# A change to a kernel

A Trainium2 kernel in Tile. Each change is traced through the code before it is run; then its result is given, and at the end why.

## The inputs

From the reference program:

~~~python
D_MODEL = 1024
BATCH = 1
SEQ = 2048
DEPTH = 1
MLSTM_HEADS = 4
MLSTM_WIDTH = 768
MLSTM_HD = MLSTM_WIDTH // MLSTM_HEADS
MLSTM_CONV = 4
GLA_HEADS = 4
GLA_WIDTH = 768
GLA_KEY_WIDTH = GLA_WIDTH // 2
GLA_DK = GLA_KEY_WIDTH // GLA_HEADS
GLA_DV = GLA_WIDTH // GLA_HEADS
GLA_GATE_RANK = 16
GLA_GATE_TAU = 16.0
S5_WIDTH = 512
S5_GROUP = 16
S5_GROUPS = S5_WIDTH // S5_GROUP
S5_STATE = 64
DT_MIN = 1e-3
DT_MAX = 1e-1
CHUNK = 64
EPS = 1e-6
IN_SIZES = (MLSTM_WIDTH, MLSTM_WIDTH, MLSTM_WIDTH, MLSTM_WIDTH, MLSTM_HEADS, MLSTM_HEADS, MLSTM_WIDTH,
            GLA_KEY_WIDTH, GLA_KEY_WIDTH, GLA_WIDTH, GLA_GATE_RANK, GLA_WIDTH,
            S5_WIDTH, S5_WIDTH,
            3 * D_MODEL)
IN_WIDTH = sum(IN_SIZES)
kernel_name = 'hybrid_mlstm_gla_s5_gated_block'
~~~

The reference program's inputs, by name, type and shape:

~~~text
x: float32 [1, 2048, 1024]
norm_w: float32 [1, 1024]
w_in: float32 [1, 1024, 10264]
mlstm_conv: float32 [1, 4, 1536]
mlstm_gate_b: float32 [1, 2, 4]
mlstm_norm: float32 [1, 768]
gla_w_alpha: float32 [1, 16, 384]
gla_b_alpha: float32 [1, 384]
gla_norm: float32 [1, 768]
s5_lam_re: float32 [1, 32, 64]
s5_lam_im: float32 [1, 32, 64]
s5_log_dt: float32 [1, 32]
s5_B_re: float32 [1, 32, 64, 16]
s5_B_im: float32 [1, 32, 64, 16]
s5_C_re: float32 [1, 32, 16, 64]
s5_C_im: float32 [1, 32, 16, 64]
s5_D: float32 [1, 512]
s5_w_glu: float32 [1, 512, 512]
w_branch_mlstm: float32 [1, 768, 1024]
w_branch_gla: float32 [1, 768, 1024]
w_branch_s5: float32 [1, 512, 1024]
w_out: float32 [1, 1024, 1024]
final_norm: float32 [1024]
~~~

## The kernel

This version passes the check below. Parts that the changes do not touch are left out, as marked.

~~~python
import math
from contextlib import ExitStack
import concourse.bass as bass
import concourse.tile as tile
from concourse import mybir
from concourse._compat import with_exitstack
F32 = mybir.dt.float32
F32R = mybir.dt.float32r
U32 = mybir.dt.uint32
AF = mybir.ActivationFunctionType
ALU = mybir.AluOpType
PSUM = bass.MemoryType.PSUM
DRAM = bass.MemoryType.DRAM
S = 2048
DM = 1024
TB = 512
NB = S // TB
CH = 128
NC = TB // CH
KD = DM // 128
EPS = 1e-6
LEVELS = (64, 32, 16, 8, 4, 2, 1)
CU, CZ = 0, 512
BV = (1024, 1432)
BQ, BK = 1816, 2200
BZ = (2584, 2968)
MA = (3352, 5272)
HP = (((0, 0, 96, 0), (1, 96, 32, 0)),
      ((1, 0, 32, 32), (1, 32, 32, 64), (2, 64, 64, 0)),
      ((2, 0, 32, 64), (3, 32, 32, 0), (3, 64, 32, 32), (3, 96, 32, 64)))
GT = 7192
SC = 0.25 * 192 ** -0.5
T8 = 8
NJ = S // T8
JB = TB // T8
GB = 4
GM = 2
B4 = 5
WB = 3
RB = 4
T2 = 5
YL = 6
T2B = 16
GBF = 6
VB = 6
LAG = (0, 1, 2)
MAGIC = 12582912.0
@with_exitstack
def hybrid_kernel(ctx: ExitStack, tc: tile.TileContext, a):
    nc = tc.nc
    x, w_in, out = a["x"], a["w_in"], a["out"]
    const = ctx.enter_context(tc.tile_pool(name="const", bufs=1))
    dram = ctx.enter_context(tc.tile_pool(name="dram", bufs=1, space=DRAM))
    hn_p = ctx.enter_context(tc.tile_pool(name="hn", bufs=KD))
    w_p = ctx.enter_context(tc.tile_pool(name="w", bufs=2))
    psd = ctx.enter_context(tc.tile_pool(name="psd", bufs=4, space=PSUM))
    psm = ctx.enter_context(tc.tile_pool(name="psm", bufs=4, space=PSUM))
    def ld(name, shape, src=None, dt=F32):
        t = const.tile(shape, dt, name=name)
        nc.sync.dma_start(out=t, in_=a[name] if src is None else src)
        return t
    ident = ld("ident", [128, 128])
    sgn = ld("sgn", [128, 1])
    mhalf = const.tile([128, 8], F32, name="mhalf")
    nc.gpsimd.memset(mhalf, -0.5)
    hnd = dram.tile([NB, KD, 128, 2, TB], F32, name="hnd")
    y_a = dram.tile([NB, 128, 16, TB], F32, name="y_a")
    u_d = dram.tile([T8, 32, 16, NJ], F32, name="u_d")
    y_d = dram.tile([T8, 32, 16, NJ], F32, name="y_d")
    m_d = dram.tile([NB, 4, TB], F32, name="m_d")
    z_d = dram.tile([NB, 4, 128, TB], F32, name="z_d")
    def split(hi, lo, src):
        nc.scalar.copy(out=hi, in_=src)
        nc.vector.tensor_tensor(out=lo, in0=src, in1=hi.bitcast(F32), op=ALU.subtract)
    pool_lo = [False]
    def wload(src, k, n):
        raw = w_p.tile([128, 512], F32, tag="raw", name="raw", bufs=RB)
        nc.sync.dma_start(out=raw[:, 0:n], in_=src(k))
        hi = w_p.tile([128, 512], F32R, tag="whi", name="whi", bufs=WB)
        lo = w_p.tile([128, 512], F32R, tag="wlo", name="wlo", bufs=WB)
        if pool_lo[0] and k % 2:
            nc.scalar.copy(out=hi[:, 0:n], in_=raw[:, 0:n])
            nc.gpsimd.tensor_tensor(out=lo[:, 0:n], in0=raw[:, 0:n], in1=hi[:, 0:n].bitcast(F32), op=ALU.subtract)
        else:
            split(hi[:, 0:n], lo[:, 0:n], raw[:, 0:n])
        return hi, lo
    def dense_fm(src, nk, n, tiles, rhs, evict):
        ps = []
        for m in range(len(tiles)):
            p = psd.tile([128, 512], F32, tag="d", name="d")
            ps.append(p)
        for k in range(nk):
            hi, lo = wload(src, k, n)
            rh, rl = rhs(k)
            for m, (o, mm) in enumerate(tiles):
                nc.tensor.matmul(ps[m][0:mm, :], lhsT=hi[:, o:o + mm], rhs=rh, start=(k == 0), stop=False)
                nc.tensor.matmul(ps[m][0:mm, :], lhsT=hi[:, o:o + mm], rhs=rl, start=False, stop=False)
                nc.tensor.matmul(ps[m][0:mm, :], lhsT=lo[:, o:o + mm], rhs=rh, start=False, stop=(k == nk - 1))
        for m in range(len(tiles)):
            evict(m, ps[m])
    def dense_tm(src, nk, n, lhs, evict):
        ps = []
        for c in range(NC):
            p = psd.tile([128, 512], F32, tag="d", name="d")
            ps.append(p)
        for k in range(nk):
            hi, lo = wload(src, k, n)
            lh, ll = lhs(k)
            for c in range(NC):
                cs = slice(c * CH, (c + 1) * CH)
                nc.tensor.matmul(ps[c][:, 0:n], lhsT=lh[:, cs], rhs=hi[:, 0:n], start=(k == 0), stop=False)
                nc.tensor.matmul(ps[c][:, 0:n], lhsT=lh[:, cs], rhs=lo[:, 0:n], start=False, stop=False)
                nc.tensor.matmul(ps[c][:, 0:n], lhsT=ll[:, cs], rhs=hi[:, 0:n], start=False, stop=(k == nk - 1))
        for c in range(NC):
            evict(c, ps[c])
    def win(off, n):
        return lambda k: w_in[k * 128:(k + 1) * 128, off:off + n]
    def full(n):
        return [(i * 128, 128) for i in range(n // 128)]
    def rsqrt(dst, src, n, pool, scale):
        v = pool.tile([128, 8], F32, tag="rsq", name="rsq", bufs=4)
        nc.vector.tensor_scalar(out=v[:, 0:n], in0=src, scalar1=scale, scalar2=EPS, op0=ALU.mult, op1=ALU.add)
        nc.gpsimd.tensor_tensor(out=dst, in0=v[:, 0:n], in1=mhalf[:, 0:n], op=ALU.pow)
    mat_d = dram.tile([32 // GB, 128, GB, 3, 128], F32, name="mat_d")
    cs_d = dram.tile([32 // GB, 128, GB, 2, NJ], F32, name="cs_d")
    rho = const.tile([128, 32], F32, name="rho")
    s5_cm = tc.tile_pool(name="s5", bufs=1, side="right")
    s5 = s5_cm.__enter__()
    hn = {}
    def hn_rhs(k):
        return hn[k][:, 0, :], hn[k][:, 1, :]
    with tc.tile_pool(name="pre", bufs=2) as pre:
        nwb = pre.tile([128, DM], F32, name="nwb", bufs=1)
        nc.sync.dma_start(out=nwb, in_=a["norm_w"].partition_broadcast(128))
        hns = {}
        def norm(b):
            hb = {}
            for k in range(KD):
                t = (pre if b % 2 else hn_p).tile([128, 2, TB], F32R, tag="hn", name="hn", bufs=KD)
                hb[k] = t
            hns[b] = hb
            for c in range(NC):
                r0 = b * TB + c * CH
                xt = pre.tile([128, DM], F32, tag="xt", name="xt")
                nc.sync.dma_start(out=xt, in_=x[r0:r0 + CH, :])
                xn = pre.tile([128, DM], F32, tag="xn", name="xn")
                ss = pre.tile([128, 1], F32, tag="ss", name="ss")
                nc.scalar.activation(out=xn, in_=xt, func=AF.Square, accum_out=ss)
                rs = pre.tile([128, 1], F32, tag="rs", name="rs")
                rsqrt(rs, ss, 1, pre, 1.0 / DM)
                nc.vector.scalar_tensor_tensor(out=xn, in0=xt, scalar=rs, in1=nwb, op0=ALU.mult, op1=ALU.mult)
                for g in range(2):
                    pt = psm.tile([128, 4, 128], F32, tag="m", name="pt")
                    for i in range(4):
                        k = g * 4 + i
                        nc.tensor.transpose(pt[:, i, :], xn[:, k * 128:(k + 1) * 128], ident)
                    for i in range(4):
                        k = g * 4 + i
                        split(hb[k][:, 0, c * CH:(c + 1) * CH], hb[k][:, 1, c * CH:(c + 1) * CH], pt[:, i, :])
        def spill(b):
            for k in range(KD):
                nc.sync.dma_start(out=hnd[b, k], in_=hns[b][k].bitcast(F32))
        def proj_c(b):
            hb = hns[b]
            def rhs(k):
                return hb[k][:, 0, :], hb[k][:, 1, :]
            def ev_u(m, ps):
                us = pre.tile([128, T8, JB], F32, tag="us", name="us")
                nc.scalar.copy(out=us, in_=ps.rearrange("p (j s) -> p s j", s=T8))
                nc.sync.dma_start(
                    out=u_d[:, 8 * m:8 * m + 8, :, b * JB:(b + 1) * JB].rearrange("s g h j -> (g h) s j"), in_=us)
            def ev_z(m, ps):
                th = pre.tile([128, TB], F32, tag="th", name="th")
                nc.scalar.activation(out=th, in_=ps, func=AF.Tanh, scale=0.5)
                zt = pre.tile([128, TB], F32, tag="zt", name="zt")
                nc.vector.scalar_tensor_tensor(out=zt, in0=th, scalar=1.0, in1=ps, op0=ALU.add, op1=ALU.mult)
                nc.sync.dma_start(out=z_d[b, m], in_=zt)
            dense_fm(win(CU, 512), KD, 512, full(512), rhs, ev_u)
            dense_fm(win(CZ, 512), KD, 512, full(512), rhs, ev_z)
        norm(NB - 1)
        s5t = s5_setup(nc, a, s5, rho, sgn)
        for b in range(NB - 1, -1, -1):
            if b:
                norm(b - 1)
# ... lines 185 to 187 left out
            for q in ((3 - b) * 2, (3 - b) * 2 + 1):
                s5_mats(nc, a, s5, s5t, psm, ident, mat_d, cs_d, q)
        hn.update(hns[0])
    s5_cm.__exit__(None, None, None)
    tl = ctx.enter_context(tc.tile_pool(name="tl", bufs=2, side="right"))
    mx = ctx.enter_context(tc.tile_pool(name="mx", bufs=2))
    gmask = const.tile([128, 7, 64], mybir.dt.uint8, name="gmask")
    gm32 = mx.tile([128, 7, 64], F32, tag="gE", name="gm32", bufs=2)
# ... lines 196 to 198 left out
    ones = const.tile([128, 1], F32, name="ones")
# ... lines 200 to 202 left out
    nwb2 = ld("nwb", [128, 6])
    nc.vector.tensor_scalar(out=nwa, in0=nwa, scalar1=0.25, scalar2=None, op0=ALU.mult)
    nc.vector.tensor_scalar(out=nwb2, in0=nwb2, scalar1=0.5, scalar2=None, op0=ALU.mult)
    gb = const.tile([128, 2], F32, name="gb")
    for r in (32, 64):
        nc.sync.dma_start(out=gb[r:r + 4, :], in_=a["gate_b"])
    walpha = const.tile([128, 4, 96], F32, name="walpha")
    nc.gpsimd.memset(walpha, 0.0)
    nc.sync.dma_start(out=walpha[0:16], in_=a["w_alpha"])
    balpha = const.tile([128, 4], F32, name="balpha")
    nc.sync.dma_start(out=balpha[0:96, :], in_=a["b_alpha"])
    dskip = ld("s5_D", [128, 4])
    cst = const.tile([128, 2, 3, 193], F32, name="cst")
    nc.gpsimd.memset(cst, 0.0)
    gst = const.tile([128, 4, 192], F32, name="gst")
    nc.gpsimd.memset(gst, 0.0)
    hist = const.tile([128, 12, 3], F32, name="hist")
    nc.gpsimd.memset(hist, 0.0)
    gat = const.tile([128, TB], F32, name="gat")
    mcar = const.tile([128, 1], F32, name="mcar")
    nc.gpsimd.memset(mcar, 0.0)
    def logsig(dst, src, bias):
        t = mx.tile([128, TB + 3], F32, tag="t2k", name="ls", bufs=T2)
        v = t[0:dst.shape[0], 0:TB]
        nc.scalar.activation(out=v, in_=src, func=AF.Abs, bias=bias)
        nc.scalar.activation(out=v, in_=v, func=AF.Exp, scale=-1.0)
        nc.scalar.activation(out=v, in_=v, func=AF.Ln, bias=1.0)
        nc.vector.tensor_scalar(out=dst, in0=src, scalar1=bias, scalar2=0.0, op0=ALU.add, op1=ALU.min)
        nc.vector.tensor_tensor(out=dst, in0=dst, in1=v, op=ALU.subtract)
    def cumsum(dst, src):
        n = src.shape[0]
        for c in range(NC):
            cs = slice(c * CH, (c + 1) * CH)
            nc.vector.tensor_tensor_scan(out=dst[:, cs], data0=ones[0:n, 0:1].to_broadcast([n, CH]), data1=src[:, cs],
                                         initial=0.0, op0=ALU.mult, op1=ALU.add)
    def silu2(dst, src):
        t = mx.tile([128, TB + 3], F32, tag="t2k", name="th", bufs=T2)
        v = t[:, 0:src.shape[-1]]
        nc.scalar.activation(out=v, in_=src, func=AF.Tanh, scale=0.5)
        nc.vector.scalar_tensor_tensor(out=dst, in0=v, scalar=1.0, in1=src, op0=ALU.add, op1=ALU.mult)
    def emit_y(b, k0, c, y, nw, nw0):
        pt = psm.tile([128, 3, 128], F32, tag="m", name="pty")
        for i in range(3):
            nc.tensor.transpose(pt[:, i, :], y[:, i * 128:(i + 1) * 128], ident)
        ys = mx.tile([128, 3, CH], F32, tag="ys", name="ys")
        for i in range(3):
            nc.scalar.activation(out=ys[:, i, :], in_=pt[:, i, :], func=AF.Copy, scale=nw[:, nw0 + i:nw0 + i + 1])
        nc.sync.dma_start(out=y_a[b, :, k0 + nw0:k0 + nw0 + 3, c * CH:(c + 1) * CH], in_=ys)
    def gla_in(b, gates):
        vts = {}
        tk = mx.tile([128, TB + 3], F32, tag="t2k", name="tkg", bufs=T2)
        tkg = tk[:, 0:TB].rearrange("p (c t) -> p c t", c=NC)
        nc.gpsimd.memset(tkg, 0.0)
        def ev_v(p):
            vt = vts[p] = []
            def ev(c, ps):
                t = mx.tile([128, 2, 193], F32, tag="v", name="v", bufs=VB)
                nc.scalar.copy(out=t[:, :, 0:192], in_=ps[:, 0:384].rearrange("p (h d) -> p h d", h=2))
                vt.append(t)
                if p == 0:
                    nc.vector.tensor_copy(out=tkg[:, c, 0:16], in_=ps[:, 384:400])
                    nc.vector.tensor_copy(out=tkg[:, c, 32:96].rearrange("p (q r) -> p q r", q=2)[:, :, 0:4],
                                          in_=ps[:, 400:408].rearrange("p (q r) -> p q r", q=2))
            return ev
        dense_tm(win(BV[0], 408), KD, 408, hn_rhs, ev_v(0))
        pt = psm.tile([128, NC, 128], F32, tag="m", name="ptk")
        for c in range(NC):
            nc.tensor.transpose(pt[:, c, :], tkg[:, c, :], ident)
        nc.vector.tensor_copy(out=gat, in_=pt.rearrange("p c t -> p (c t)"))
        qk = {}
        for p in range(2):
            for nm in "qk":
                t = mx.tile([128, 2, TB], F32, tag="b4", name="g" + nm, bufs=B4)
                qk[nm, p] = t
        def ev_qk(nm):
            def ev(m, ps):
                for h, r0, n, d0 in HP[m]:
                    o = qk[nm, h // 2][d0:d0 + n, h % 2, :]
                    if nm == "q":
                        nc.scalar.copy(out=o, in_=ps[r0:r0 + n, :])
                    else:
                        nc.scalar.activation(out=o, in_=ps[r0:r0 + n, :], func=AF.Copy, scale=96 ** -0.5)
            return ev
        dense_fm(win(BQ, 384), KD, 384, full(384), hn_rhs, ev_qk("q"))
        dense_fm(win(BK, 384), KD, 384, full(384), hn_rhs, ev_qk("k"))
        bs = []
        for p in range(2):
            lt = mx.tile([128, 2, TB], F32, tag="b4", name="glt", bufs=B4)
            ls = mx.tile([128, 2, TB], F32, tag="gE", name="gls", bufs=2)
            for j in range(2):
                h = 2 * p + j
                pa = psm.tile([128, TB], F32, tag="m", name="pa")
                nc.tensor.matmul(pa[0:96, :], lhsT=walpha[:, h, :], rhs=gat, start=True, stop=True)
                nc.scalar.activation(out=ls[0:96, j, :], in_=pa[0:96, :], func=AF.Abs, bias=balpha[0:96, h:h + 1])
                nc.vector.tensor_scalar(out=lt[0:96, j, :], in0=pa[0:96, :], scalar1=balpha[0:96, h:h + 1], scalar2=0.0,
                                        op0=ALU.add, op1=ALU.min)
            nc.scalar.activation(out=ls[0:96], in_=ls[0:96], func=AF.Exp, scale=-1.0)
            nc.scalar.activation(out=ls[0:96], in_=ls[0:96], func=AF.Ln, bias=1.0)
            nc.gpsimd.tensor_tensor(out=lt[0:96], in0=lt[0:96], in1=ls[0:96], op=ALU.subtract)
            b2 = mx.tile([128, 2, TB], F32, tag="gb2", name="gb2", bufs=2)
            for j in range(2):
                cumsum(b2[0:96, j, :], lt[0:96, j, :])
            bs.append(b2)
        return vts, qk, bs, ev_v
    def gla_pair(b, p, g_in):
        vts, qk, bs, ev_v = g_in
        if p:
            dense_tm(win(BV[1], 384), KD, 384, hn_rhs, ev_v(1))
        q2, k2, b2, vt = qk["q", p], qk["k", p], bs[p], vts[p]
        gt = []
        def ev_g(c, ps):
            t = mx.tile([128, 384], F32, tag="g", name="g", bufs=GBF)
            silu2(t, ps[:, 0:384])
            gt.append(t)
        dense_tm(win(BZ[p], 384), KD, 384, hn_rhs, ev_g)
        A = mx.tile([128, 2, TB], F32, tag="gA", name="gA", bufs=1)
        def level(E, l, h):
            P = psm.tile([128, 2 * NC, 64], F32, tag="m", name="P")
            for j in range(2):
                for c in range(NC):
                    Ec = E[0:96, j, c * CH:(c + 1) * CH]
                    nc.tensor.matmul(P[:, j * NC + c, :], lhsT=Ec, rhs=Ec.rearrange("p (n m) -> p n m", m=2 * h)[:, :, h:2 * h],
                                     start=True, stop=True)
            n = CH // (2 * h)
            nc.vector.copy_predicated(A.rearrange("p j (c n m) -> p (j c) n m", n=n, m=2 * h)[:, :, :, h:2 * h],
                                      gmask[:, l, :].rearrange("p (n m) -> p n m", m=h).unsqueeze(1).to_broadcast([128, 2 * NC, n, h]),
                                      P.rearrange("p c (n m) -> p c n m", m=h))
        qk2 = mx.tile([128, 2, TB], F32, tag="gE", name="qk2", bufs=2)
        nc.gpsimd.tensor_tensor(out=qk2[0:96], in0=q2[0:96], in1=k2[0:96], op=ALU.mult)
        dg = psm.tile([128, 2 * NC, 1], F32, tag="m", name="dg")
        for j in range(2):
            for c in range(NC):
                nc.tensor.matmul(dg[:, j * NC + c, :], lhsT=qk2[0:96, j, c * CH:(c + 1) * CH], rhs=ones[0:96, 0:1], start=True, stop=True)
        ds = mx.tile([128, 2 * NC, 1], F32, tag="ds", name="ds")
        nc.vector.tensor_copy(out=ds, in_=dg)
        nc.gpsimd.tensor_tensor(out=A.rearrange("p j (c t) -> p (j c) t", t=CH), in0=ident.unsqueeze(1).to_broadcast([128, 2 * NC, CH]),
                                in1=ds.to_broadcast([128, 2 * NC, CH]), op=ALU.mult)
        for l, h in enumerate(LEVELS):
            E = mx.tile([128, 2, TB], F32, tag="gE", name="gE", bufs=2)
            def vw(t):
                return t[0:96, :, :].rearrange("p a (n m) -> p (a n) m", m=2 * h)
            e, bb, qq, kk = vw(E), vw(b2), vw(q2), vw(k2)
            n = TB // h
# ... lines 346 to 352 left out
        qe = mx.tile([128, 2, TB], F32, tag="gE", name="gqe", bufs=2)
        nc.scalar.activation(out=qe[0:96], in_=b2[0:96], func=AF.Exp, scale=1.0 / 16)
        el = mx.tile([128, 2, NC], F32, tag="el", name="el")
# ... lines 356 to 358 left out
        kl = mx.tile([128, 2, TB], F32, tag="gE", name="gkl", bufs=2)
# ... lines 360 to 364 left out
        for c in range(NC):
            cs = slice(c * CH, (c + 1) * CH)
            hb = psm.tile([128, 2, 192], F32, tag="m", name="hb")
            for j in range(2):
                h = 2 * p + j
                nc.tensor.matmul(hb[:, j, :], lhsT=A[:, j, cs], rhs=vt[c][:, j, 0:192], start=True, stop=False)
                nc.tensor.matmul(hb[:, j, :], lhsT=qe[0:96, j, cs], rhs=gst[0:96, h, :], start=False, stop=True)
            pk = psm.tile([128, 2, 96], F32, tag="m", name="pk")
            for j in range(2):
                nc.tensor.transpose(pk[:, j, :], kl[0:96, j, cs], ident[0:96, 0:96])
            kt = mx.tile([128, 2, 96], F32, tag="wt", name="gkt")
            nc.scalar.copy(out=kt, in_=pk)
            su = psm.tile([128, 2, 192], F32, tag="m", name="su")
# ... lines 378 to 383 left out
            y = mx.tile([128, 384], F32, tag="y", name="y")
            ss = mx.tile([128, 2], F32, tag="ss", name="ss", bufs=4)
# ... lines 386 to 388 left out
            rs = mx.tile([128, 2], F32, tag="rs", name="rs", bufs=4)
# ... lines 390 to 395 left out
    def mlstm_gates(b):
        def cv(ap):
            return ap.rearrange("p (c t) -> p c t", c=NC)
        g1 = mx.tile([128, TB + 1], F32, tag="gE", name="g1", bufs=2)
        lf, bc, t2, mt = g1[0:4, 0:TB], g1[32:36, 0:TB], g1[64:68, 0:TB], g1[96:100, :]
        af, ai = gat[32:36, :], gat[64:68, :]
        u, M = gat[0:4, :], bc
        logsig(lf, af, gb[32:36, 1:2])
        nc.vector.tensor_scalar(out=ai, in0=ai, scalar1=gb[64:68, 0:1], scalar2=None, op0=ALU.add)
        cumsum(bc, lf)
        nc.vector.tensor_copy(out=mt[:, 0:1], in_=mcar[0:4, :])
        nc.vector.tensor_tensor_scan(out=mt[:, 1:TB + 1], data0=lf, data1=ai, initial=mcar[0:4, 0:1], op0=ALU.add, op1=ALU.max)
        nc.vector.tensor_copy(out=mcar[0:4, :], in_=mt[:, TB:TB + 1])
        nc.vector.tensor_tensor(out=u, in0=ai, in1=bc, op=ALU.subtract)
        nc.vector.tensor_tensor(out=M, in0=mt[:, 1:TB + 1], in1=bc, op=ALU.subtract)
        nc.sync.dma_start(out=m_d[b], in_=M)
        mp = cv(mt[:, 0:TB])[:, :, 0:1].to_broadcast([4, NC, CH])
        nc.vector.tensor_tensor(out=cv(t2), in0=mp, in1=cv(M), op=ALU.subtract)
        nc.scalar.activation(out=gat[32:36, :], in_=t2, func=AF.Exp)
        nc.scalar.activation(out=gat[64:68, :], in_=mt[:, 1:TB + 1], func=AF.Exp, scale=-1.0)
        ml = cv(M)[:, :, CH - 1:CH].to_broadcast([4, NC, CH])
        nc.vector.tensor_tensor(out=cv(lf), in0=cv(u), in1=ml, op=ALU.subtract)
        nc.scalar.activation(out=gat[96:100, :], in_=lf, func=AF.Exp)
        pt = psm.tile([128, NC, 128], F32, tag="m", name="ptg")
        for c in range(NC):
            nc.tensor.transpose(pt[:, c, :], gat[:, c * CH:(c + 1) * CH], ident)
        tg = mx.tile([128, NC, 4, 4], F32, tag="tg", name="tg")
        nc.vector.tensor_copy(out=tg, in_=pt.rearrange("p c (q r) -> p c q r", q=4)[:, :, :, 0:4])
        pw = psm.tile([128, NC, 4], F32, tag="m", name="pw")
        nc.tensor.matmul(pw, lhsT=ident[:, 127:128].to_broadcast([128, 128]), rhs=tg[:, :, 1, :], start=True, stop=True)
        wp = mx.tile([128, NC, 4], F32, tag="wp", name="wp")
        nc.vector.tensor_copy(out=wp, in_=pw)
        return tg, wp
    def mlstm_pair(b, p, gates):
        ma, mb, mc = (mx.tile([128, 2, TB], F32, tag="b4", name="m" + i, bufs=B4) for i in "abc")
# ... lines 431 to 433 left out
        def ev_conv(isk):
            def ev(m, ps):
                t = (6 if isk else 0) + 3 * p + m
                raw = mx.tile([128, TB + 3], F32, tag="t2k", name="craw", bufs=T2)
                nc.vector.tensor_copy(out=raw[:, 0:3], in_=hist[:, t, :])
                nc.scalar.copy(out=raw[:, 3:TB + 3], in_=ps)
                nc.vector.tensor_copy(out=hist[:, t, :], in_=raw[:, TB:TB + 3])
                at = mx.tile([128, TB + 3], F32, tag="t2k", name="cacc", bufs=T2)
                acc = at[:, 0:TB]
                nc.vector.tensor_scalar(out=acc, in0=raw[:, 0:TB], scalar1=convw[:, t, 0:1], scalar2=None, op0=ALU.mult)
                for i in range(1, 4):
                    nc.vector.scalar_tensor_tensor(out=acc, in0=raw[:, i:TB + i], scalar=convw[:, t, i:i + 1], in1=acc,
                                                   op0=ALU.mult, op1=ALU.add)
                silu2(k3[m] if isk else q3[m], acc)
            return ev
        o0 = MA[p]
        dense_fm(win(o0, 384), KD, 384, full(384), hn_rhs, ev_conv(False))
        dense_fm(win(o0 + 384, 384), KD, 384, full(384), hn_rhs, ev_conv(True))
        vt, gt = [], []
        def ev_v(c, ps):
            t = mx.tile([128, 2, 193], F32, tag="v", name="v", bufs=VB)
            nc.scalar.copy(out=t[:, :, 0:192], in_=ps[:, 0:384].rearrange("p (h d) -> p h d", h=2))
            nc.gpsimd.memset(t[:, :, 192:193], 1.0)
            vt.append(t)
        def ev_z(c, ps):
            t = mx.tile([128, 384], F32, tag="g", name="g", bufs=GBF)
            silu2(t, ps[:, 0:384])
            gt.append(t)
        def ev_o(c, ps):
            t = mx.tile([128, TB + 3], F32, tag="t2k", name="tho", bufs=T2)
            nc.scalar.activation(out=t[:, 0:384], in_=ps[:, 0:384], func=AF.Tanh, scale=0.5)
            nc.vector.scalar_tensor_tensor(out=gt[c], in0=t[:, 0:384], scalar=1.0, in1=gt[c], op0=ALU.add, op1=ALU.mult)
        dense_tm(win(o0 + 768, 384), KD, 384, hn_rhs, ev_v)
        dense_tm(win(o0 + 1536, 384), KD, 384, hn_rhs, ev_z)
        dense_tm(win(o0 + 1152, 384), KD, 384, hn_rhs, ev_o)
        tg, wp = gates["tg"]
        h0 = 2 * p
        Mm = mx.tile([128, 2, TB], F32, tag="gA", name="Mm", bufs=1)
        nc.sync.dma_start(out=Mm, in_=m_d[b, h0:h0 + 2, :].partition_broadcast(128))
        Mv = Mm.rearrange("p j (c t) -> p (j c) t", c=NC)
        nc.gpsimd.tensor_tensor(out=Mv, in0=Mv, in1=tmask.unsqueeze(1).to_broadcast([128, 2 * NC, CH]), op=ALU.add)
        wp1 = mx.tile([128, NC], F32, tag="wp1", name="wp1")
        nc.vector.tensor_copy(out=wp1[0:64, :], in_=wp[0:64, :, h0])
        nc.vector.tensor_copy(out=wp1[64:128, :], in_=wp[64:128, :, h0 + 1])
        C = cst[:, p]
        for c in range(NC):
# ... lines 480 to 482 left out
            for j in range(2):
                t = psm.tile([128, CH + 193], F32, tag="m", name="sp")
                si.append(t)
                for i, (r0, r1, kk) in enumerate(parts[j]):
                    nc.tensor.matmul(t[:, 0:CH], lhsT=k3[kk][r0:r1, cs], rhs=q3[kk][r0:r1, cs], start=(i == 0), stop=(i == 1))
            wt = mx.tile([128, 2, CH], F32, tag="wt", name="wt")
            for j in range(2):
                nc.scalar.activation(out=wt[:, j, :], in_=Mm[:, j, cs], func=AF.Exp, scale=-1.0,
                                     bias=tg[:, c, 0, h0 + j:h0 + j + 1])
                nc.vector.scalar_tensor_tensor(out=wt[:, j, :], in0=si[j][:, 0:CH], scalar=SC, in1=wt[:, j, :],
                                               op0=ALU.mult, op1=ALU.mult)
            ni = psm.tile([128, 2, 193], F32, tag="m", name="ni")
            for j in range(2):
                nc.tensor.matmul(ni[:, j, :], lhsT=wt[:, j, :], rhs=v[:, j, :], start=True, stop=True)
            for j in range(2):
                for i, (r0, r1, kk) in enumerate(parts[j]):
                    nc.tensor.matmul(si[j][:, CH:CH + 193], lhsT=q3[kk][r0:r1, cs], rhs=C[r0:r1, kk, :], start=(i == 0), stop=(i == 1))
            num = mx.tile([128, 2, 193], F32, tag="num", name="num")
            for j in range(2):
                nc.scalar.activation(out=num[:, j, :], in_=si[j][:, CH:CH + 193], func=AF.Copy, scale=tg[:, c, 1, h0 + j:h0 + j + 1])
            nc.vector.tensor_tensor(out=num, in0=ni, in1=num, op=ALU.add)
            pk = psm.tile([128, 384], F32, tag="m", name="pkm")
            for i in range(3):
                nc.tensor.transpose(pk[:, i * 128:(i + 1) * 128], k3[i][:, cs], ident)
            kt = mx.tile([128, 384], F32, tag="mkt", name="mkt")
            for j in range(2):
                js = slice(j * 192, (j + 1) * 192)
                nc.vector.tensor_scalar(out=kt[:, js], in0=pk[:, js], scalar1=tg[:, c, 3, h0 + j:h0 + j + 1], scalar2=SC,
                                        op0=ALU.mult, op1=ALU.mult)
            sa = psm.tile([128, 2, 193], F32, tag="m", name="sa")
            nc.tensor.matmul(sa[:, 0, :], lhsT=kt[:, 0:128], rhs=v[:, 0, :], start=True, stop=True)
            nc.tensor.matmul(sa[:, 1, :], lhsT=kt[:, 256:384], rhs=v[:, 1, :], start=True, stop=True)
            sb = psm.tile([128, 193], F32, tag="m", name="sb")
            nc.tensor.matmul(sb[0:64, :], lhsT=kt[:, 128:192], rhs=v[:, 0, :], start=True, stop=True)
            nc.tensor.matmul(sb[64:128, :], lhsT=kt[:, 192:256], rhs=v[:, 1, :], start=True, stop=True)
            for i, sc, src in ((0, wp[:, c, h0:h0 + 1], sa[:, 0, :]), (1, wp1[:, c:c + 1], sb),
                               (2, wp[:, c, h0 + 1:h0 + 2], sa[:, 1, :])):
                nc.vector.scalar_tensor_tensor(out=C[:, i, :], in0=C[:, i, :], scalar=sc, in1=src, op0=ALU.mult, op1=ALU.add)
            sm = mx.tile([128, 8, 2], F32, tag="sm", name="sm", bufs=4)
# ... lines 522 to 525 left out
            bs = mx.tile([128, 2, 6], F32, tag="bs", name="bs", bufs=4)
            mv = mx.tile([128, 2, 2], F32, tag="mv", name="mv", bufs=4)
# ... lines 528 to 535 left out
            y = mx.tile([128, 384], F32, tag="y", name="y")
# ... lines 537 to 541 left out
    def gate(bi, f):
        sg = []
        def ev(m, ps):
            t = tl.tile([128, TB], F32, tag="t2", name="sg", bufs=T2B)
            nc.scalar.activation(out=t, in_=ps, func=AF.Tanh, scale=0.5)
            sg.append(t)
        dense_fm(win(GT + bi * DM + f * 512, 512), KD, 512, full(512), hn_rhs, ev)
        return sg
    def branch(b, acc, bi, f, sg, yl):
        nk, k0, wb = ((6, 0, a["w_ba"]), (6, 6, a["w_bb"]), (4, 12, a["w_bc"]))[bi]
        def y_rhs(k):
            if k not in yl:
                raw = w_p.tile([128, 512], F32, tag="raw", name="yraw", bufs=RB)
                nc.sync.dma_start(out=raw, in_=y_a[b, :, k0 + k])
                t = tl.tile([128, 2, TB], F32R, tag="yl", name="yl", bufs=YL)
                nc.scalar.copy(out=t[:, 0, :], in_=raw)
                nc.gpsimd.tensor_tensor(out=t[:, 1, :], in0=raw, in1=t[:, 0, :].bitcast(F32), op=ALU.subtract)
                yl[k] = t
            return yl[k][:, 0, :], yl[k][:, 1, :]
        def ev(m, ps):
            nc.vector.scalar_tensor_tensor(out=sg[m], in0=sg[m], scalar=1.0, in1=ps, op0=ALU.add, op1=ALU.mult)
            i = 4 * f + m
            if i not in acc:
                acc[i] = sg[m]
            else:
                nc.gpsimd.tensor_tensor(out=acc[i], in0=acc[i], in1=sg[m], op=ALU.add)
        dense_fm(lambda k: wb[k * 128:(k + 1) * 128, f * 512:(f + 1) * 512], nk, 512, full(512), y_rhs, ev)
    def tail(b, mg):
        fnb = mx.tile([128, DM], F32, tag="gE", name="fnb", bufs=2)
        nc.sync.dma_start(out=fnb, in_=a["final_norm"].partition_broadcast(128))
        ot = {}
        def m_lhs(k):
            t = tl.tile([128, 2, TB], F32R, tag="yl", name="mgs", bufs=YL)
            nc.scalar.activation(out=t[:, 0, :], in_=mg[k], func=AF.Copy, scale=0.5)
            nc.vector.scalar_tensor_tensor(out=t[:, 1, :], in0=mg[k], scalar=0.5, in1=t[:, 0, :].bitcast(F32),
                                           op0=ALU.mult, op1=ALU.subtract)
            return t[:, 0, :], t[:, 1, :]
        ss = tl.tile([128, NC, 2], F32, tag="oss", name="oss")
        for f in range(2):
            def ev_o(c, ps):
                r0 = b * TB + c * CH
                t = tl.tile([128, TB], F32, tag="t2", name="ot", bufs=T2B)
                xr = mx.tile([128, TB + 3], F32, tag="t2k", name="xr", bufs=T2)[:, 0:TB]
                nc.sync.dma_start(out=xr, in_=x[r0:r0 + CH, f * 512:(f + 1) * 512])
                nc.vector.tensor_tensor(out=t, in0=ps, in1=xr, op=ALU.add)
                nc.scalar.activation(out=xr, in_=t, func=AF.Square, accum_out=ss[:, c, f:f + 1])
                ot[c, f] = t
                if f == 1:
                    s1 = tl.tile([128, 2], F32, tag="s1", name="s1", bufs=4)
                    nc.vector.tensor_tensor(out=s1[:, 0:1], in0=ss[:, c, 0:1], in1=ss[:, c, 1:2], op=ALU.add)
                    rsqrt(s1[:, 1:2], s1[:, 0:1], 1, tl, 1.0 / DM)
                    for ff in range(2):
                        nc.vector.scalar_tensor_tensor(out=ot[c, ff], in0=ot[c, ff], scalar=s1[:, 1:2],
                                                       in1=fnb[:, ff * 512:(ff + 1) * 512], op0=ALU.mult, op1=ALU.mult)
                        nc.sync.dma_start(out=out[r0:r0 + CH, ff * 512:(ff + 1) * 512], in_=ot[c, ff])
            dense_tm(lambda k: a["w_out"][k * 128:(k + 1) * 128, f * 512:(f + 1) * 512], KD, 512,
                     m_lhs, ev_o)
    nq = 32 // GM
    s5q = [s5_main(nc, a, mx, s5t, psm, mat_d, cs_d, u_d, y_d, q) for q in range(nq)]
    def s5_steps(i0, i1):
        for i in range(i0, i1):
            for st in (2, 1, 0):
                if 0 <= i - LAG[st] < nq:
                    next(s5q[i - LAG[st]])
    for b in range(NB):
        if b:
            hn.clear()
            for k in range(KD):
                t = hn_p.tile([128, 2, TB], F32R, tag="hn", name="hn")
                nc.sync.dma_start(out=t.bitcast(F32), in_=hnd[b, k])
                hn[k] = t
        gates = {}
        gi = gla_in(b, gates)
        gla_pair(b, 0, gi)
        gla_pair(b, 1, gi)
        gates["tg"] = mlstm_gates(b)
        mlstm_pair(b, 0, gates)
        mlstm_pair(b, 1, gates)
        acc = {}
        n5 = nq + LAG[2]
        for i, bi in enumerate((1, 0, 2)):
            sg = [gate(bi, f) for f in range(2)]
            if bi == (2 if b == 0 else 0):
                c_final(nc, a, mx, tl, b, dskip, u_d, y_d, z_d, y_a, dense_fm, split, full)
            yl = {}
            for f in range(2):
                branch(b, acc, bi, f, sg[f], yl)
                if b == 0 and bi < 2:
                    j = 2 * i + f
                    s5_steps(j * n5 // 4, (j + 1) * n5 // 4)
        tail(b, acc)
def s5_setup(nc, a, s5, rho, sgn):
    lre = s5.tile([128, 32], F32, name="lre")
    lim = s5.tile([128, 32], F32, name="lim")
    ldt = s5.tile([128, 32], F32, name="ldt")
    nc.sync.dma_start(out=lre, in_=a["lam_re"])
    nc.sync.dma_start(out=lim, in_=a["lam_im"])
    nc.sync.dma_start(out=ldt, in_=a["log_dt"].partition_broadcast(128))
    V = nc.vector
    n_t = [0]
    def new():
        n_t[0] += 1
        t = s5.tile([128, 32], F32, name=f"s5c{n_t[0]}", tag=f"s5c{n_t[0]}")
        return t
    def tt(x, y, op):
        t = new()
        V.tensor_tensor(out=t, in0=x, in1=y, op=op)
        return t
    def ts(x, s1, op0, s2=None, op1=None, t=None):
        t = new() if t is None else t
        if s2 is None:
            V.tensor_scalar(out=t, in0=x, scalar1=s1, scalar2=None, op0=op0)
        else:
            V.tensor_scalar(out=t, in0=x, scalar1=s1, scalar2=s2, op0=op0, op1=op1)
        return t
    M, A_, SB = ALU.mult, ALU.add, ALU.subtract
    lr = ts(lre, -1e-4, ALU.min)
# ... lines 659 to 725 left out
def s5_mats(nc, a, s5, t, psm, ident, mat_d, cs_d, q):
    G = nc.gpsimd
    V = nc.vector
    M, A_, SB = ALU.mult, ALU.add, ALU.subtract
    gs = slice(q * GB, (q + 1) * GB)
    def bc(ap, shape):
        for _ in range(len(shape) - 2):
            ap = ap.unsqueeze(len(ap.shape))
        return ap.to_broadcast(shape)
    raw = s5.tile([128, 4, GB, 16], F32, tag="raw5", name="raw5")
    nc.sync.dma_start(out=raw[:, 0:2], in_=a["s5_B"][:, :, gs, :])
    nc.sync.dma_start(out=raw[:, 2:4], in_=a["s5_C"][:, :, gs, :])
    P = s5.tile([128, GB, 2, T8 + 1, 16], F32, tag="P5", name="P5")
    W = s5.tile([128, GB, 2, T8, 16], F32, tag="W5", name="W5")
    ma = s5.tile([128, GB, 2, 16], F32, tag="ma5", name="ma5")
    mb = s5.tile([128, GB, 2, 16], F32, tag="mb5", name="mb5")
# ... lines 742 to 744 left out
    def step(dst, src, re, im):
        sh = [128, GB, 2, 16]
        G.tensor_tensor(out=ma, in0=src, in1=bc(t[re][:, gs], sh), op=M)
        G.tensor_tensor(out=mb, in0=src, in1=bc(t[im][:, gs], sh), op=M)
        G.tensor_tensor(out=dst[:, :, 0, :], in0=ma[:, :, 0, :], in1=mb[:, :, 1, :], op=A_)
        G.tensor_tensor(out=dst[:, :, 1, :], in0=ma[:, :, 1, :], in1=mb[:, :, 0, :], op=SB)
# ... lines 751 to 755 left out
    CS = s5.tile([128, GB, 2, NJ], F32, tag="CS5", name="CS5")
    tm = s5.tile([128, 2, GB, 2, NJ // 2], F32, tag="tm5", name="tm5")
# ... lines 758 to 760 left out
    en = s5.tile([128, GB, 2], F32, tag="en5", name="en5")
    e2 = s5.tile([128, GB, 2], F32, tag="e25", name="e25")
# ... lines 763 to 775 left out
    mt = s5.tile([128, GB, 3, 128], F32, tag="mt5", name="mt5")
    pt = psm.tile([128, GB, 128], F32, tag="m", name="pt5")
    for g in range(GB):
        nc.tensor.transpose(pt[:, g, :], W[:, g, 0].rearrange("p s h -> p (s h)"), ident)
    nc.scalar.copy(out=mt[:, :, 0, :], in_=pt)
    pk = psm.tile([128, GB, 128], F32, tag="m", name="pk5")
    for g in range(GB):
        nc.tensor.matmul(pk[0:16, g, :], lhsT=W[:, g, 0, T8 - 1, :], rhs=P[:, g, 0, 0:T8, :], start=True, stop=True)
    ka = s5.tile([16, GB, 128], F32, tag="ka5", name="ka5")
    nc.scalar.copy(out=ka, in_=pk[0:16])
    nc.scalar.copy(out=mt[:, :, 1, :], in_=P[:, :, 0, 1:T8 + 1, :].rearrange("p g t h -> p g (t h)"))
# ... lines 787 to 790 left out
def s5_main(nc, a, mx, t, psm, mat_d, cs_d, u_d, y_d, q):
    V = nc.vector
    M, A_, SB = ALU.mult, ALU.add, ALU.subtract
    qq, g0 = divmod(q * GM, GB)
    def half(t, i):
        return t[:, i, :].rearrange("p (g j) -> p g j", g=GM)
    mt = {}
    for g in range(GM):
        mt[g] = mx.tile([128, 3, 128], F32, tag="g", name="mt", bufs=GBF)
        nc.sync.dma_start(out=mt[g], in_=mat_d[qq, :, g0 + g])
    CS = mx.tile([128, GM, 2, NJ], F32, tag="b4", name="CS", bufs=B4)
    nc.sync.dma_start(out=CS, in_=cs_d[qq, :, g0:g0 + GM])
    uz = mx.tile([128, 2, GM * NJ], F32, tag=("gb2", "gE")[q % 2], name="uz5", bufs=2)
# ... lines 804 to 807 left out
    def rot(o, sw, src_ps, src, sign):
        nc.scalar.dma_start(out=sw[0:64], in_=src[64:128])
        nc.scalar.dma_start(out=sw[64:128], in_=src[0:64])
        nc.gpsimd.tensor_tensor(out=sw, in0=sw, in1=si, op=M)
        V.tensor_tensor(out=o, in0=src_ps, in1=co, op=M)
        V.tensor_tensor(out=o, in0=o, in1=sw, op=sign)
    yield
    zp = psm.tile([128, GM, NJ], F32, tag="m", name="zp")
    for g in range(GM):
        nc.tensor.matmul(zp[:, g, :], lhsT=mt[g][:, 0, :], rhs=ut[:, g, :], start=True, stop=True)
    nc.scalar.copy(out=zs, in_=zp)
    ra = mx.tile([128, 2, GM * NJ], F32, tag=("gA", "b4", "b4")[q % 3], name="ra5", bufs=(1, B4, B4)[q % 3])
    sw, sc = half(ra, 0), half(ra, 1)
# ... lines 821 to 827 left out
    yp = psm.tile([128, GM, NJ], F32, tag="m", name="yp")
    for g in range(GM):
        nc.tensor.matmul(yp[:, g, :], lhsT=mt[g][:, 2, :], rhs=ut[:, g, :], start=True, stop=False)
        nc.tensor.matmul(yp[:, g, 1:NJ], lhsT=mt[g][:, 1, :], rhs=xs[:, g, 0:NJ - 1], start=False, stop=True)
    t4 = mx.tile([128, TB + 3], F32, tag="t2k", name="y5", bufs=T2)
    yt = t4[:, 0:TB].rearrange("p (g j) -> p g j", g=GM)
    nc.scalar.copy(out=yt, in_=yp)
    for g in range(GM):
        nc.sync.dma_start(out=y_d[:, q * GM + g], in_=yt[:, g, :])
    yield
def c_final(nc, a, mx, tl, b, dskip, u_d, y_d, z_d, y_a, dense_fm, split, full):
    V = nc.vector
    yg, yr = {}, {}
    js = slice(b * JB, (b + 1) * JB)
    def tmp(name):
        t = mx.tile([128, TB + 3], F32, tag="t2k", name=name, bufs=T2)
        return t[:, 0:TB]
    for i in range(4):
        yt = tmp("yt").rearrange("p (s j) -> p s j", s=T8)
        ut = tmp("ut").rearrange("p (s j) -> p s j", s=T8)
        nc.sync.dma_start(out=yt, in_=y_d[:, 8 * i:8 * i + 8, :, js].rearrange("s g h j -> (g h) s j"))
        nc.sync.dma_start(out=ut, in_=u_d[:, 8 * i:8 * i + 8, :, js].rearrange("s g h j -> (g h) s j"))
        V.scalar_tensor_tensor(out=yt, in0=ut, scalar=dskip[:, i:i + 1], in1=yt, op0=ALU.mult, op1=ALU.add)
        nc.scalar.activation(out=ut, in_=yt, func=AF.Square)
        V.tensor_scalar(out=ut, in0=ut, scalar1=0.044715, scalar2=1.0, op0=ALU.mult, op1=ALU.add)
        V.tensor_tensor(out=ut, in0=ut, in1=yt, op=ALU.mult)
        nc.scalar.activation(out=ut, in_=ut, func=AF.Tanh, scale=math.sqrt(2.0 / math.pi))
        if i % 2 == 0:
            g2 = mx.tile([128, 2, TB], F32, tag="gb2", name="yg", bufs=2)
        g = g2[:, i % 2, :]
        V.scalar_tensor_tensor(out=g.rearrange("p (j s) -> p s j", s=T8), in0=ut, scalar=1.0, in1=yt, op0=ALU.add, op1=ALU.mult)
        r = tl.tile([128, 2, TB], F32R, tag="yl", name="yr", bufs=YL)
        split(r[:, 0, :], r[:, 1, :], g)
        yg[i], yr[i] = g, r
    def ev(m, ps):
        th = tmp("thc")
        nc.scalar.activation(out=th, in_=ps, func=AF.Tanh, scale=0.25)
        V.scalar_tensor_tensor(out=th, in0=th, scalar=1.0, in1=yg[m], op0=ALU.add, op1=ALU.mult)
        zt = tmp("ztc")
        nc.sync.dma_start(out=zt, in_=z_d[b, m])
        V.scalar_tensor_tensor(out=th, in0=th, scalar=0.125, in1=zt, op0=ALU.mult, op1=ALU.mult)
        nc.sync.dma_start(out=y_a[b, :, 12 + m], in_=th)
    dense_fm(lambda k: a["w_glu"][k * 128:(k + 1) * 128, :], 4, 512, full(512), lambda k: (yr[k][:, 0, :], yr[k][:, 1, :]), ev)
_INS = ['x', 'norm_w', 'w_in', 'mlstm_conv', 'mlstm_gate_b', 'mlstm_norm', 'gla_w_alpha', 'gla_b_alpha',
        'gla_norm', 's5_lam_re', 's5_lam_im', 's5_log_dt', 's5_B_re', 's5_B_im', 's5_C_re', 's5_C_im', 's5_D',
        's5_w_glu', 'w_branch_mlstm', 'w_branch_gla', 'w_branch_s5', 'w_out', 'final_norm']
_OUTS = [((1, 2048, 1024), 'float32')]
def _layout(inp):
    import numpy as np
    g = {n: np.asarray(inp[n])[0] if n != 'final_norm' else np.asarray(inp[n]) for n in _INS}
    w = g['w_in']
    cols = [w[:, 6168:7192]]
# ... lines 880 to 892 left out
    def dup(t):
        return np.concatenate([t, t], axis=0)
    d['lam_re'] = dup(g['s5_lam_re'].T)
    d['lam_im'] = dup(g['s5_lam_im'].T)
    d['log_dt'] = g['s5_log_dt']
    br, bi = g['s5_B_re'].transpose(1, 0, 2), g['s5_B_im'].transpose(1, 0, 2)
    cr, ci = g['s5_C_re'].transpose(2, 0, 1), g['s5_C_im'].transpose(2, 0, 1)
    d['s5_B'] = np.stack([np.concatenate([br, bi], 0), np.concatenate([bi, br], 0)], axis=1)
    d['s5_C'] = np.stack([np.concatenate([cr, ci], 0), np.concatenate([ci, cr], 0)], axis=1)
    d['s5_D'] = g['s5_D'].reshape(4, 128).T
# ... lines 903 to 917 left out
def kernel(**inputs):
# ... lines 919 to 925 left out
    for name, arr in _layout(inputs).items():
        arrays[f"in_{name}_dram"] = arr
        args[name] = nc.dram_tensor(f"in_{name}_dram", arr.shape, _mybir.dt.from_np(arr.dtype), kind="ExternalInput").ap()
    for i, (shape, dtype) in enumerate(_OUTS):
        dt = _mybir.dt.from_np(_np.dtype(dtype))
        o = nc.dram_tensor(f"out_{i}_dram", shape, dt, kind="ExternalOutput").ap()
# ... lines 932 to 938 left out
~~~

## The check

Each version is built for the chip and then run in the instruction-level simulator with its race detector on. The run must end, and the outputs must be finite and agree with the reference within bounds. A version can fail by a data race, a semaphore race, a deadlock, NaN or inf, wrong values, a read of memory that it has not written, or a refusal by the build. The simulator fills memory that was never written with NaN and refuses most reads of bytes that still belong to an earlier tile. Tile gives a tile its slot at its first write; tiles of one tag take their slots in the order in which the code first writes them, while other ready work may be reordered; a deadlock over slots is found when the kernel is built. The race detector takes semaphore waits and drains, with what follows from them, as order. Queue order serves between TensorE's matmuls and transposes, except in the row-tile case below; on another engine it does not order a compute instruction's write after an earlier compute instruction's read, whatever the distance. It also counts as data races, when nothing orders them, two engines on one PSUM bank and 32-partition quadrant, reads included; two matmuls from different row tiles of one tiling mode into one bank and quadrant; and two Pool instructions in which different Q7 cores both read or both write the same 16 partitions, the cores being counted from each operand's start partition. A wait on an engine's compute instruction covers its earlier compute instructions. Most reads of SBUF or PSUM bytes last written under another tensor's name are refused, padding included.

## Change 1, to the kernel above

~~~diff
--- before.py
+++ after.py
@@ -37,6 +37,8 @@
 GM = 2
 B4 = 5
 WB = 3
+CF = 0
+HOIST = (0, 3, 3, 3)
 RB = 4
 T2 = 5
 YL = 6
@@ -248,7 +250,7 @@
         for i in range(3):
             nc.scalar.activation(out=ys[:, i, :], in_=pt[:, i, :], func=AF.Copy, scale=nw[:, nw0 + i:nw0 + i + 1])
         nc.sync.dma_start(out=y_a[b, :, k0 + nw0:k0 + nw0 + 3, c * CH:(c + 1) * CH], in_=ys)
-    def gla_in(b, gates):
+    def gla_in(b):
         vts = {}
         tk = mx.tile([128, TB + 3], F32, tag="t2k", name="tkg", bufs=T2)
         tkg = tk[:, 0:TB].rearrange("p (c t) -> p c t", c=NC)
@@ -466,7 +468,7 @@
         dense_tm(win(o0 + 768, 384), KD, 384, hn_rhs, ev_v)
         dense_tm(win(o0 + 1536, 384), KD, 384, hn_rhs, ev_z)
         dense_tm(win(o0 + 1152, 384), KD, 384, hn_rhs, ev_o)
-        tg, wp = gates["tg"]
+        tg, wp = gates
         h0 = 2 * p
         Mm = mx.tile([128, 2, TB], F32, tag="gA", name="Mm", bufs=1)
         nc.sync.dma_start(out=Mm, in_=m_d[b, h0:h0 + 2, :].partition_broadcast(128))
@@ -603,33 +605,43 @@
             for st in (2, 1, 0):
                 if 0 <= i - LAG[st] < nq:
                     next(s5q[i - LAG[st]])
-    for b in range(NB):
+    def start(b):
         if b:
-            hn.clear()
             for k in range(KD):
                 t = hn_p.tile([128, 2, TB], F32R, tag="hn", name="hn")
                 nc.sync.dma_start(out=t.bitcast(F32), in_=hnd[b, k])
                 hn[k] = t
-        gates = {}
-        gi = gla_in(b, gates)
+        return gla_in(b)
+    gi = start(0)
+    n5 = nq + LAG[2]
+    for b in range(NB):
+        pool_lo[0] = True
         gla_pair(b, 0, gi)
         gla_pair(b, 1, gi)
-        gates["tg"] = mlstm_gates(b)
-        mlstm_pair(b, 0, gates)
-        mlstm_pair(b, 1, gates)
+        tg = mlstm_gates(b)
+        mlstm_pair(b, 0, tg)
+        mlstm_pair(b, 1, tg)
+        pool_lo[0] = False
         acc = {}
-        n5 = nq + LAG[2]
         for i, bi in enumerate((1, 0, 2)):
             sg = [gate(bi, f) for f in range(2)]
-            if bi == (2 if b == 0 else 0):
+            if bi == 2 and HOIST[b] == 0 and b + 1 < NB:
+                gi = start(b + 1)
+            if bi == (2 if b == 0 else CF):
                 c_final(nc, a, mx, tl, b, dskip, u_d, y_d, z_d, y_a, dense_fm, split, full)
+            if bi == 2 and HOIST[b] == 1 and b + 1 < NB:
+                gi = start(b + 1)
             yl = {}
             for f in range(2):
                 branch(b, acc, bi, f, sg[f], yl)
                 if b == 0 and bi < 2:
                     j = 2 * i + f
                     s5_steps(j * n5 // 4, (j + 1) * n5 // 4)
+        if HOIST[b] == 2 and b + 1 < NB:
+            gi = start(b + 1)
         tail(b, acc)
+        if HOIST[b] == 3 and b + 1 < NB:
+            gi = start(b + 1)
 def s5_setup(nc, a, s5, rho, sgn):
     lre = s5.tile([128, 32], F32, name="lre")
     lim = s5.tile([128, 32], F32, name="lim")
~~~

### Trace

1. The diff, hunk by hunk.
 - Constants: `CF = 0` and `HOIST = (0, 3, 3, 3)` are added.
 - `gla_in(b, gates)` becomes `gla_in(b)`; its tags are t2k, v, b4, gE, gb2, m and d, and raw, whi and wlo through `wload`, plus the constant tile `gat`.
 - `mlstm_pair` unpacks `tg, wp = gates` directly.
 - Loop: the reload of `hn` and `gla_in` move into `start(b)`. `start(0)` runs before the loop. `start(b + 1)` runs at one of four points chosen by `HOIST[b]`. `hn.clear()` is gone.
 - `pool_lo[0]` is True around the two GLA and two mLSTM pairs, and False elsewhere.
 - `c_final` is called at `bi == (2 if b == 0 else CF)`, which gives the old block positions.

2. Python names. `mlstm_gates` ends in `return tg, wp`, and the loop passes that tuple as `gates`, so the unpacking matches. `gla_in` does not use its old argument in any printed line. `n5` is now computed once, before its first use in `s5_steps`. Nothing is left undefined.

3. `pool_lo`. For odd k, ScalarE copies `raw` into `hi`, then Pool writes `lo = raw - hi`. All three are SBUF tiles, each starting at partition 0, and Pool touches no PSUM. `y_rhs` already runs a Pool subtract into an F32R tile with a bitcast F32 operand. Tile tracks both producers of the pair before the matmuls. Pool core k works on its own 16 partitions here, so no core crosses another. This is legal.

4. Which placement runs when. b=0: `HOIST[0] == 0`, so `start(1)` runs at bi=2, after both `gate(2, f)` calls and before `c_final(0)`, because the `HOIST[b] == 0` test comes first. b=1 and b=2: `start(b + 1)` runs after `tail`, which is the old order. b=3: `b + 1 < NB` is false. Only the first trip changes the sequence.

5. Could the early reload of `hn` damage block 0? `start(1)` first writes eight new tiles of tag hn (bufs=KD=8). The last block-0 readers of `hn` are the matmuls of `gate(2, 0)` and `gate(2, 1)`, already in the code. `branch` takes `y_rhs`, `tail` takes `m_lhs`, and `c_final` takes `yr`. Each DMA waits for the old tile's release. `hn[k] = t` replaces all eight keys, so the missing `clear` has no effect. Closed.

6. `gat`. `gla_in(1)` rewrites it with the `tensor_copy` from `ptk`. Block 0's users are the `walpha` matmuls of `gla_in(0)`, and `mlstm_gates(0)` and its transposes, all earlier in code, and block 0's results sit in `tg` and `wp`. A tracked write after read closes this one. `hist`, `cst` and `gst` are not touched by `gla_in`.

7. What does `gla_in(1)` leave live until block 1's pairs?
 - v: 4 of 6 slots.
 - b4: `qk` holds 4 of 5; `glt` takes the fifth and releases it after the cumsums.
 - gb2: `b2` is made for p=0 and p=1 with `bufs=2` and kept in `bs`, so 2 of 2 slots are held.
 - gE: `gls` is released after the Pool subtract.
 The readers of `bs[0]` are in `gla_pair(1, 0)` and those of `bs[1]` in `gla_pair(1, 1)`; a printed one is `nc.scalar.activation(out=qe[0:96], in_=b2[0:96], func=AF.Exp, ...)`.

8. Who uses gb2 between `start(1)` and those pairs? `c_final(0)` does: `if i % 2 == 0: g2 = mx.tile([128, 2, TB], F32, tag="gb2", name="yg", bufs=2)`. That is one tile at i=0 and a second at i=2. They are first written after the two `gb2` tiles of block 1, in tag order. The s5 `uz5` tiles of that tag come earlier, since all `s5_steps` run at bi=1 and bi=0. Their last generator steps are j=3, which reaches `4 * n5 // 4 = n5`, so they are finished.

9. Can work reordered across `c_final(0)` free both slots? The first `yg` needs one `b2` release. The second needs another: either `b2[1]`, or the first `yg`. The first `yg` is read by `ev` as `yg[m]` after a `dense_fm` with nk=4, whose k=2 and k=3 operands `yr[2]`, `yr[3]` are split from the second `yg`. It therefore cannot be released first. So `b2[1]` must be, which means `gla_pair(1, 1)` must do its reads before `c_final(0)` completes.

10. Can `gla_pair(1, 1)` get there? Its level matmuls write `P` in tag m, and its copies write `A` in tag gA with bufs=1, so `A` of pair 0 must be released through the `hb` matmuls of all four chunks. All pair-1 m tiles also follow pair 0's m tiles with only 4 slots. Pair 0's gate tiles come from `dense_tm(win(BZ[0], 384), ..., ev_g)`, whose psd tiles of tag d follow those of `c_final(0)`, `branch` and `tail(0)`. `silu2` likewise takes t2k tiles after `thc`, `ztc` and `xr`. The d tiles of `c_final(0)` wait for `yr[2]`.

11. The lines of `gla_pair` that consume `gt`, evacuate `hb` and emit `y` are partly left out. `gt` has no printed reader, and `emit_y` with its `pty` tile of tag m is the only printed route from `y` to `y_a`, so the per-chunk chain through m tiles is inferred rather than read. With it, `pty` for chunk 0 waits on `gt`, on tag d, on `c_final(0)`, on the second `yg`, on `b2[1]`, on `gla_pair(1, 1)`, on later m tiles, and so back to `pty`. That is a closed ring.

12. Remaining places. In `tail(0)`, `fnb` takes a gE slot after `gls` is released, with no conflict of its own. `yl` and `t2` are not held by `gla_in`. The b4 tag has no user between `start(1)` and block 1. Later blocks run `c_final` before `start(b + 1)`, so gb2 is free there. The `HOIST == 1` position, after `c_final`, would not meet step 9's order, but it is never selected.

13. Forecast. No race, NaN or illegal operand appears. The one fault is the hold on gb2: two `b2` tiles live in two slots while `c_final(0)` wants both. No order of ready work frees the second, since psd, t2k and psm follow code order. The cycle should be found over slots when the kernel is built. The residual doubt is the unseen part of `gla_pair`.

Verdict before the run: it deadlocks (chance of passing: 5 in 100).

### Result

The version deadlocked.

~~~text
DeadlockException: Deadlock detected!
Tile hn_16016 (needed by I-16017, InstDMACopy from kernel.py::612) is waiting for a slot of tag 'hn' (without tag= or offset=, a tile's tag is its name) of pool 'hn' (bufs=8); all of that tag's slots are held by hn_9282, hn_9284, hn_9286, hn_9288, hn_9290, hn_9292, hn_9294, hn_9296.
Tile ut_9810 (needed by I-9812, InstDMACopy from kernel.py::861) is waiting for a slot of tag 't2k' of pool 'mx' (bufs=5); all of that tag's slots are held by ut_9783, ut_9797, yt_9782, yt_9796, yt_9809.
Tile whi_9896 (needed by I-9898, InstTensorCopy from kernel.py::75) is waiting for a slot of tag 'whi' (without tag= or offset=, a tile's tag is its name) of pool 'w' (bufs=3); all of that tag's slots are held by whi_9842, whi_9860, whi_9878.
Tile yg_9791 (needed by I-9792, InstTensorScalarPtr from kernel.py::870) is waiting for a slot of tag 'gb2' of pool 'mx' (bufs=2); all of that tag's slots are held by gb2_9751, gb2_9773.
Tile gkl_10847 (needed by I-10848, InstTensorTensor from kernel.py::364) is waiting for a slot of tag 'gE' of pool 'mx' (bufs=2); all of that tag's slots are held by fnb_10128, gqe_10842.
If the tiles on a line above must be live at the same time, raise bufs= for their tag or give some of them another tag.
  line 945, in kernel: with _tile.TileContext(nc, schedule_with_timeline_sim=True) as tc:
~~~

## Trying a fix

Steps 8 and 9 found it: gb2_9751 and gb2_9773 are the two `b2` tiles, and yg_9791 (line 870) is the `yg` of `c_final(0)`. A repair must put `start(1)` after `c_final(0)`; `HOIST[0] = 1` does so, hoists still and adds no buffer.

~~~diff
--- before.py
+++ after.py
@@ -39,5 +39,5 @@
 WB = 3
 CF = 0
-HOIST = (0, 3, 3, 3)
+HOIST = (1, 3, 3, 3)
 RB = 4
 T2 = 5
~~~

Both `yg` tiles now precede both `b2` tiles, and `ev` ends their use without block 1. After `start(1)`, `branch` and `tail(0)` take no gb2 slot; four b4 and four v tiles stay held, within 5 and 6. `fnb` follows the short-lived `gls` and is released by `tail(0)` without block 1. No space is added. What remains is a fault in the Pool subtracts that the build failure hid, which seems unlikely. Chance of passing: 90 in 100.

The patched version passed the check.

The run confirms that the build and the check pass with `start(1)` after `c_final(0)`; the patched version was not run on a chip. The patch cures the hold. It gives up placing `start(1)` ahead of `c_final(0)`, but keeps it before the last `branch` calls and `tail(0)`. "A repair must put `start(1)` after `c_final(0)`" is too strong: by the count, four `gb2` slots or another tag for `yg` would also break the hold, untested.

## Why change 1 failed

The rule is that tiles of one tag are first written in code order and keep their slots until released; it comes from the check's text. Before the change `gla_in` of the next block ran at the head of the next trip, so `c_final` had taken and finished with its `gb2` tiles before any `b2` of that block was written.

On a chip. The build stops while the instructions are being ordered, so no program exists and nothing reaches a chip.

The trace in hindsight. The forecast was right. Steps 7 and 8 decided it. Step 12 is false in "with no conflict of its own": fnb_10128 holds one of the two `gE` slots for which gkl_10847 waits. The same step holds on `HOIST == 1`, the position that the patched version selects. The message shows the stop one tile earlier than the second `yg` that steps 9 and 13 follow: yg_9791 belongs to i=0, so already the first `yg` got no slot, and pair 0, not `gla_pair(1, 1)`, is where work stopped. Step 11 inferred its chain through `pty` from left-out lines; the message shows the ring closing earlier, at `gE`. The left-out lines of `gla_pair` remain unread, so which of them keeps the first `b2` is still inferred.

To carry over. When a producer is hoisted above another stage, list the tiles it leaves live and compare each tag's free slots with what that stage first writes. Count also the tiles a later stage can fetch early, such as `fnb`, because they hold slots while that stage is stuck.
